# A change to a kernel

A Trainium2 kernel in Tile. Each change is traced through the code before it is run; then its result is given, and at the end why.

## The inputs

From the reference program:

~~~python
D_MODEL = 1024
BATCH = 1
SEQ = 1024
DEPTH = 2
HEAD_DIM = 64
D_MIX = D_MODEL
N_Q_HEADS = 8
N_KV_HEADS = 2
GQA_GROUP = N_Q_HEADS // N_KV_HEADS
ATTN_W = N_Q_HEADS * HEAD_DIM
KV_W = N_KV_HEADS * HEAD_DIM
N_SG_HEADS = 4
SG_W = N_SG_HEADS * HEAD_DIM
SG_CHUNK = 128
N_CONV_GROUPS = 4
CONV_W = N_CONV_GROUPS * HEAD_DIM
CONV_K = 3
D_FF = 2816
Q_BLOCK = 128
GRID_W = 64
ROPE_THETA = 10000.0
AXIS_DIM = HEAD_DIM // 2
EPS = 1e-6
PROJ_SPLITS = (ATTN_W, KV_W, KV_W, SG_W, SG_W, CONV_W, CONV_W, CONV_W)
PROJ_W = sum(PROJ_SPLITS)
kernel_name = "hybrid_parallel_heads_encoder"
_drawn_inputs = setup_inputs
def setup_inputs(seed: int = 0) -> dict:
    key = jax.random.key(seed)
    ks = jax.random.split(key, 16)
    f32 = jnp.float32
    nrm = lambda k, shape, s: jax.random.normal(k, shape, f32) * s
    res_scale = (2.0 * DEPTH) ** -0.5
    return {
        "x": jax.random.normal(ks[0], (BATCH, SEQ, D_MODEL), f32),
        "norm1_g": 1.0 + nrm(ks[1], (DEPTH, D_MODEL), 0.02),
        "w_in": nrm(ks[2], (DEPTH, D_MODEL, PROJ_W), D_MODEL ** -0.5),
        "q_norm_g": 1.0 + nrm(ks[3], (DEPTH, HEAD_DIM), 0.02),
        "k_norm_g": 1.0 + nrm(ks[4], (DEPTH, HEAD_DIM), 0.02),
        "sg_norm_g": 1.0 + nrm(ks[5], (DEPTH, SG_W), 0.02),
        "sg_w": nrm(ks[6], (DEPTH, N_SG_HEADS, SG_CHUNK, SG_CHUNK), 0.5 * SG_CHUNK ** -0.5),
        "sg_b": 1.0 + nrm(ks[7], (DEPTH, N_SG_HEADS, SG_CHUNK), 0.1),
        "conv_w": nrm(ks[8], (DEPTH, CONV_K, CONV_W), CONV_K ** -0.5),
        "w_out": nrm(ks[9], (DEPTH, D_MIX, D_MODEL), D_MIX ** -0.5 * res_scale),
        "norm2_g": 1.0 + nrm(ks[10], (DEPTH, D_MODEL), 0.02),
        "ffn_w_up": nrm(ks[11], (DEPTH, D_MODEL, 2 * D_FF), D_MODEL ** -0.5),
        "ffn_conv_w": nrm(ks[12], (DEPTH, CONV_K, 2 * D_FF), CONV_K ** -0.5),
        "ffn_w_down": nrm(ks[13], (DEPTH, D_FF, D_MODEL), D_FF ** -0.5 * res_scale),
    }
def setup_inputs(seed=0):
    import zlib
    import numpy as np
    out = dict(_drawn_inputs(seed))
    spreads = {}
    factors = {'norm1_g': 3.778,
     'q_norm_g': 32.478,
     'k_norm_g': 34.12,
     'sg_norm_g': 40.319,
     'norm2_g': 18.286,
     'sg_b': 4.008}
    for name, (base, spread) in spreads.items():
        noise = np.random.default_rng([zlib.crc32(name.encode()), seed]).standard_normal(out[name].shape)
        drawn = base * np.exp(spread * noise) if base else spread * noise
        out[name] = __import__('jax').numpy.asarray(drawn.astype(out[name].dtype))
    for name, factor in factors.items():
        out[name] = (out[name] * factor).astype(out[name].dtype)
    return out
~~~

## The kernel

This version passes the check below.

~~~python
from contextlib import ExitStack
import concourse.bass as bass
import concourse.tile as tile
from concourse import mybir
from concourse._compat import with_exitstack
from concourse.masks import make_identity
F32 = mybir.dt.float32
F32R = mybir.dt.float32r
AF = mybir.ActivationFunctionType
ALU = mybir.AluOpType
AX = mybir.AxisListType
P = 128
D = 1024
NT = 1024
NB = NT // P
KC = D // P
DFF = 2816
NFF = DFF // P
EPS = 1e-6
C_K, C_SU, C_CB, C_CC, C_CX = 512, 768, 1280, 1536, 1792
FILL = (4.0, 1.5, 3.0)
TAIL = 1
LAG = 2
SLOTS = (0, 1, 3, 4)
QSLOT = 5
CHUNKS = (2, 3, 3, 3)
DW = (("E3", "E4", "E8", "W3"), ("H4", "E3", "E4"), ("H2", "E8", "W3"), ("H4", "E3", "E4"))
DA = ("E0", "E1", "E2", "E5")
DRING = (
    "W1", "W4", "Z0", "Z1", "G0", "G2", "G3", "W2", "E6", "E7", "E9", "G6", "G7", "W0",
    "W5", "G4", "G1", "G5",
)
D_LO = "vpvp"
D_T = "p"
D_SUM = "vvvv"
D_FIN = "vvvvvvvv"
UPRING = ("E5", "E0", "E1", "E2", "E6", "E7", "E9", "G6", "G7")
GK = "W0"
assert 2 * sum(CHUNKS) == NFF
WO_RAW = ("E5", "G1", "G0", "W1")
WO_H = "aaaa"
WO_L = "vpvp"
PRE = 16.0
CW0 = ("E8", "E1", "W0")
KVLEAD = 1
SGB = 3
QT0 = KVLEAD + 7
CWE = ("p", "p")
class Trunk:
    def __init__(self, ctx, tc, ins, out):
        self.tc, self.nc, self.out = tc, tc.nc, out
        self.i = ins
        nc = self.nc
        self.sb = ctx.enter_context(tc.tile_pool(name="sb", bufs=1))
        self.sm = ctx.enter_context(tc.tile_pool(name="sm", bufs=1))
        self.ps = ctx.enter_context(
            tc.tile_pool(name="ps", bufs=2, space=bass.MemoryType.PSUM)
        )
        self.n = 0
        self.ident = self.sm.tile([P, P], F32, tag="ident", name="ident")
        make_identity(nc, self.ident)
        self.identr = self.sm.tile([P, P], F32R, tag="identr", name="identr")
        nc.vector.tensor_copy(self.identr, self.ident)
        self.mhalf = self.sm.tile([P, 8], F32, tag="mhalf", name="mhalf")
        nc.gpsimd.memset(self.mhalf, -0.5)
        self.accn = 0
        self.splitn = 0
    def name(self, s):
        self.n += 1
        return f"{s}_{self.n}"
    def slot(self, tag, shape, dt=F32):
        return self.sb.tile([P] + list(shape), dt, tag=tag, name=self.name(tag))
    def S(self, tag, shape=(1024,), dt=F32):
        return self.slot(tag, shape, dt)
    def small(self, tag, shape, dt=F32, bufs=2):
        return self.sm.tile(list(shape), dt, tag=tag, bufs=bufs, name=self.name(tag))
    def big(self, dt=F32):
        return self.ps.tile([P, 1024], dt, tag="big", bufs=2, name=self.name("big"))
    def acc(self, kind=None, dt=F32):
        if kind is None:
            kind = ("pa", "po", "pa", "pf")[self.accn % 4]
            self.accn += 1
        return self.ps.tile(
            [P, 512], dt, tag=kind, bufs=2 if kind == "pa" else 1, name=self.name(kind)
        )
    def copy(self, eng, out, in_):
        nc = self.nc
        if eng == "a":
            nc.scalar.activation(out, in_, AF.Copy)
        elif eng == "v":
            nc.vector.tensor_copy(out, in_)
        else:
            nc.gpsimd.tensor_scalar(
                out=out, in0=in_, scalar1=1.0, scalar2=1.0, op0=ALU.mult, op1=ALU.mult
            )
    def split(self, h, l, src, eh, el):
        self.copy(eh, h, src)
        e = self.nc.vector if el == "v" else self.nc.gpsimd
        e.tensor_tensor(out=l, in0=src, in1=h.bitcast(F32), op=ALU.subtract)
    def rstd(self, ss, n, width=1, tag=""):
        ms = self.small("ms" + tag, [P, width], bufs=2)
        self.nc.gpsimd.tensor_scalar(
            out=ms, in0=ss, scalar1=1.0 / n, scalar2=EPS, op0=ALU.mult, op1=ALU.add
        )
        r = self.small("rs" + tag, [P, width], bufs=3)
        self.nc.gpsimd.tensor_tensor(out=r, in0=ms, in1=self.mhalf[:, 0:width], op=ALU.pow)
        return r
    def mm3(self, out, lh, ll, rh, rl, start, stop):
        mm = self.nc.tensor.matmul
        mm(out, lh, rh, start=start, stop=False)
        mm(out, lh, rl, start=False, stop=False)
        mm(out, ll, rh, start=False, stop=stop)
    def wpiece(self, src, raw, h, l, eh="p", el="p"):
        sh = list(src.shape[1:])
        w = self.S(raw, sh)
        self.nc.sync.dma_start(w, src)
        th, tl = self.S(h, sh, F32R), self.S(l, sh, F32R)
        self.split(th, tl, w, eh, el)
        return th, tl
    def consts(self, L):
        nc, i = self.nc, self.i
        raw = self.S("W4", [2, P])
        nc.gpsimd.memset(raw, 0.0)
        fw = i["ffn_conv_w"][L]
        for k in range(2):
            nc.sync.dma_start(
                raw[44 * k : 44 * k + 44, 0, :], fw[k].rearrange("(m c) -> m c", c=P)
            )
        nc.sync.dma_start(raw[0:44, 1, :], fw[2].rearrange("(m c) -> m c", c=P))
        nc.sync.dma_start(
            raw[88:94, 0, :], i["conv_w"][L].rearrange("k (j c) -> (k j) c", c=P)
        )
        nc.sync.dma_start(raw[94:98, 0, :], i["sg_b"][L])
        pt = self.acc()
        for j in range(2):
            nc.tensor.transpose(pt[:, j * P : (j + 1) * P], raw[:, j, :], self.ident)
        cst = self.small("cst", [P, 172], bufs=1)
        nc.vector.tensor_copy(cst, pt[:, 0:172])
        self.cst = cst
        half = self.small("csth", [P, 3, 22], bufs=1)
        for k, o in enumerate((22, 66, 150)):
            nc.vector.tensor_scalar_mul(half[:, k, :], cst[:, o : o + 22], 0.5)
        self.csth = half
        gs = self.small("gs", [P, 384], bufs=1)
        nc.sync.dma_start(gs[:, 0:64], i["q_norm_g"][L].partition_broadcast(P))
        nc.sync.dma_start(gs[:, 64:128], i["k_norm_g"][L].partition_broadcast(P))
        nc.sync.dma_start(gs[:, 128:384], i["sg_norm_g"][L].partition_broadcast(P))
        self.gs = gs
    def fcw(self, m, k):
        if m >= NFF:
            return self.csth[:, k, m - NFF : m - NFF + 1]
        o = (0, 44, 128)[k] + m
        return self.cst[:, o : o + 1]
    def ropetabs(self):
        nc = self.nc
        cs = self.S("W4", [2, 8, 64])
        nc.sync.dma_start(cs[:, 0], self.i["cos_tab"].rearrange("(b p) c -> p b c", p=P))
        nc.sync.dma_start(cs[:, 1], self.i["sin_tab"].rearrange("(b p) c -> p b c", p=P))
        res = []
        for n, tag in ((0, "Z0"), (1, "Z1")):
            g = self.gs[:, n * 64 : n * 64 + 64]
            if n == 0:
                g2 = self.small("gq", [P, 64], bufs=1)
                nc.vector.tensor_scalar_mul(g2, g, 0.125)
                g = g2
            t = self.slot(tag, [2, 8, 64])
            nc.vector.tensor_tensor(
                out=t[:, 0], in0=cs[:, 0], in1=g.unsqueeze(1).to_broadcast([P, 8, 64]),
                op=ALU.mult,
            )
            gv = g.rearrange("p (x s f) -> p x s f", x=2, s=2)
            tv = t[:, 1].rearrange("p b (x s f) -> p b x s f", x=2, s=2)
            sv = cs[:, 1].rearrange("p b (x s f) -> p b x s f", x=2, s=2)
            for x in range(2):
                for s in range(2):
                    nc.vector.tensor_tensor(
                        out=tv[:, :, x, s, :],
                        in0=sv[:, :, x, s, :],
                        in1=gv[:, x, 1 - s, :].unsqueeze(1).to_broadcast([P, 8, 16]),
                        op=ALU.mult,
                    )
            res.append(t)
        self.qtab, self.ktab = res
    def load_g(self, g, tag):
        t = self.slot(tag, [D])
        self.nc.sync.dma_start(t, g.partition_broadcast(P))
        return t
    def alloc_hT(self):
        tags = [p[hl] for hl in range(2) for p in self.hreg]
        return [self.slot(t, [KC, 512], F32R) for t in tags]
    def norm_a(self, b, xt, g, tags):
        nc = self.nc
        xs = self.S(tags[b % 2])
        ss = self.small("ss", [P, 1], bufs=4)
        nc.scalar.activation(xs, xt, AF.Square, accum_out=ss)
        r = self.rstd(ss, D, tag="x")
        nc.vector.scalar_tensor_tensor(
            out=xs, in0=xt, scalar=r, in1=g, op0=ALU.mult, op1=ALU.mult
        )
        return xs
    def norm_b(self, b, xs, hT):
        nc = self.nc
        pt = self.big()
        for k in range(KC):
            nc.tensor.transpose(
                pt[:, k * P : (k + 1) * P], xs[:, k * P : (k + 1) * P], self.ident
            )
        h, l = hT[b // 4], hT[2 + b // 4]
        s = slice((b % 4) * P, (b % 4 + 1) * P)
        pv = pt.rearrange("p (k t) -> p k t", k=KC)
        self.nc.scalar.activation(h[:, :, s], pv, AF.Copy)
        nc.vector.tensor_tensor(
            out=l[:, :, s], in0=pv, in1=h[:, :, s].bitcast(F32), op=ALU.subtract
        )
    def hblk(self, hT, b, k):
        s = slice((b % 4) * P, (b % 4 + 1) * P)
        return hT[b // 4][:, k, s], hT[2 + b // 4][:, k, s]
    def tok_mm(self, acc, hT, b, W, kper):
        for k in range(KC):
            lh, ll = self.hblk(hT, b, k)
            wh, wl = W[k // kper]
            self.mm3(acc, lh, ll, wh[:, k % kper, :], wl[:, k % kper, :], k == 0, k == KC - 1)
    def chan_mm_steps(self, acc, hT, half, W):
        wh, wl = W
        mm = self.nc.tensor.matmul
        for k in range(KC):
            h, l = hT[half][:, k, :], hT[2 + half][:, k, :]
            for j, (a, b) in enumerate(((wh, h), (wh, l), (wl, h))):
                mm(acc, a[:, k, :], b, start=k + j == 0, stop=k == KC - 1 and j == 2)
                if k < KC - 1 or j < 2:
                    yield
    def chan_mm(self, acc, hT, half, W):
        wh, wl = W
        for k in range(KC):
            self.mm3(
                acc, wh[:, k, :], wl[:, k, :], hT[half][:, k, :], hT[2 + half][:, k, :],
                k == 0, k == KC - 1,
            )
    def w_cols(self, L, c0, n):
        return self.i["w_in"][L][:, c0 : c0 + n].rearrange("(k p) c -> p k c", p=P)
    def load_wsv(self, L, js=range(4)):
        v = self.w_cols(L, C_SU, 512)
        raws = ("E8", "E9", "G6", "W0") if L == 0 else ("E8", "E9", "E8", "E9")
        for j in js:
            self.wsv[j] = self.wpiece(
                v[:, 2 * j : 2 * j + 2, :], raws[j], f"E{j}", f"E{4 + j}",
                *(("a", "v") if L == 0 and j % 2 == 0 else ("p", "p")),
            )
    def susv(self, L, b, hT):
        nc = self.nc
        if b % 4 == 0:
            self.su[b // 4] = self.S(f"G{b // 4}", [4, 256])
            self.vnh[b // 4] = self.S(f"G{2 + b // 4}", [4, 256], F32R)
            self.vnl[b // 4] = self.S(f"G{4 + b // 4}", [4, 256], F32R)
        acc = self.acc()
        self.tok_mm(acc, hT, b, self.wsv, 2)
        nc.scalar.activation(self.su[b // 4][:, b % 4, :], acc[:, 0:256], AF.Copy)
        vn = self.S("W5", [256])
        ss = self.small("ssv", [P, 1], bufs=2)
        nc.scalar.activation(vn, acc[:, 256:512], AF.Square, accum_out=ss)
        r = self.rstd(ss, 256, tag="v")
        nc.vector.scalar_tensor_tensor(
            out=vn, in0=acc[:, 256:512], scalar=r, in1=self.gs[:, 128:384],
            op0=ALU.mult, op1=ALU.mult,
        )
        self.split(self.vnh[b // 4][:, b % 4, :], self.vnl[b // 4][:, b % 4, :], vn, "p", "p")
    def load_sgw(self, L):
        nc = self.nc
        ws = self.S("W4", [4, P])
        nc.sync.dma_start(ws, self.i["sg_w"][L].rearrange("h p q -> p h q"))
        pt = self.acc()
        for h in range(4):
            nc.tensor.transpose(pt[:, h * P : (h + 1) * P], ws[:, h, :], self.ident)
        t = self.S("W2", [2, 4, P], F32R)
        pv = pt.rearrange("p (h q) -> p h q", h=4)
        nc.scalar.activation(t[:, 0], pv, AF.Copy)
        nc.vector.tensor_tensor(out=t[:, 1], in0=pv, in1=t[:, 0].bitcast(F32), op=ALU.subtract)
        self.wst = t
    def sg_half(self, half):
        nc = self.nc
        for h in range(4):
            acc = self.acc()
            av = acc[:, 0:256].rearrange("p (n c) -> p n c", c=64)
            cs = slice(h * 64, h * 64 + 64)
            self.mm3(
                av, self.wst[:, 0, h, :], self.wst[:, 1, h, :],
                self.vnh[half][:, :, cs], self.vnl[half][:, :, cs], True, True,
            )
            u = self.su[half][:, :, cs]
            nc.vector.scalar_tensor_tensor(
                out=u, in0=av, scalar=self.cst[:, 94 + h : 95 + h], in1=u,
                op0=ALU.add, op1=ALU.mult,
            )
        B = self.S(("E2", "W2")[half], [2, 512])
        for kc in range(2):
            acc = self.acc()
            for n in range(4):
                nc.tensor.transpose(
                    acc[:, n * P : (n + 1) * P],
                    self.su[half][:, n, kc * P : (kc + 1) * P], self.ident,
                )
            nc.scalar.activation(B[:, kc, :], acc, AF.Copy)
        self.mB[half] = B
    def conv3(self, t, u, w):
        nc = self.nc
        nc.scalar.activation(t, u, AF.Copy, scale=w[1])
        nc.vector.scalar_tensor_tensor(
            out=t[:, 1:NT], in0=u[:, 0 : NT - 1], scalar=w[0], in1=t[:, 1:NT],
            op0=ALU.mult, op1=ALU.add,
        )
        nc.vector.scalar_tensor_tensor(
            out=t[:, 0 : NT - 1], in0=u[:, 1:NT], scalar=w[2], in1=t[:, 0 : NT - 1],
            op0=ALU.mult, op1=ALU.add,
        )
    def cw_load(self, L, c0, n):
        return self.wpiece(
            self.w_cols(L, c0, P), "E5" if n else CW0[0], ("G6", "G7")[n % 2] if n else CW0[1],
            ("W0", "W3")[n % 2] if n else CW0[2], *(CWE if n == 0 else ("p", "p")),
        )
    def conv_steps(self, L, hT):
        nc = self.nc
        order = [(j, c) for j in range(2) for c in (C_CC, C_CX, C_CB)]
        self.mC = [None, None]
        W = {0: self.cw_load(L, order[0][1], 0)}
        for n, (j, c) in enumerate(order):
            if n + 1 < len(order):
                j2, c2 = order[n + 1]
                W[n + 1] = self.cw_load(L, c2 + j2 * P, n + 1)
            if c == C_CC:
                cc = self.S("G1")
            elif c == C_CX:
                t = self.mC[j] = self.S(("Z0", "Z1")[j])
            for half in range(2):
                s = slice(half * 512, half * 512 + 512)
                pm = self.acc("pf")
                yield from self.chan_mm_steps(pm, hT, half, W[n])
                if c == C_CC:
                    nc.scalar.activation(cc[:, s], pm, AF.Copy)
                elif c == C_CX:
                    nc.vector.tensor_tensor(out=cc[:, s], in0=pm, in1=cc[:, s], op=ALU.mult)
                    if half == 1:
                        w = [self.cst[:, 88 + 2 * k + j : 89 + 2 * k + j] for k in range(3)]
                        self.conv3(t, cc, w)
                else:
                    nc.vector.tensor_tensor(out=t[:, s], in0=pm, in1=t[:, s], op=ALU.mult)
                yield
    def load_kvw(self, L):
        v = self.w_cols(L, C_K, 256)
        self.kvw = [
            self.wpiece(v[:, 4 * j : 4 * j + 4, :], ("E8", "E9")[j], ("G6", "G7")[j],
                        ("W0", "W3")[j], "a", "v")
            for j in range(2)
        ]
    def load_qw(self, L):
        v = self.w_cols(L, 0, 512)
        h, l = (self.slot(t, [KC, 512], F32R) for t in self.xreg)
        for j in range(4):
            raw = self.S(("E8", "E9")[j % 2], [2, 512])
            self.nc.sync.dma_start(raw, v[:, 2 * j : 2 * j + 2, :])
            s = slice(2 * j, 2 * j + 2)
            self.split(h[:, s], l[:, s], raw, "pa"[j % 2], "pv"[j % 2])
        self.qw = [(h, l)]
    def rope(self, dst, acc, nh, tab, b, tmp):
        nc = self.nc
        w = nh * 64
        a3 = acc[:, 0:w].rearrange("p (h c) -> p h c", c=64)
        t1 = tmp[:, 0, 0:w].rearrange("p (h c) -> p h c", c=64)
        t2 = tmp[:, 1, 0:w].rearrange("p (h c) -> p h c", c=64)
        nc.scalar.activation(t2, a3, AF.Square)
        ss = self.small("ssq", [P, 8], bufs=2)
        nc.vector.tensor_reduce(out=ss[:, 0:nh], in_=t2, op=ALU.add, axis=AX.X)
        r = self.rstd(ss[:, 0:nh], 64, nh)
        C = tab[:, 0, b, :].unsqueeze(1).to_broadcast([P, nh, 64])
        nc.vector.tensor_tensor(out=t1, in0=a3, in1=C, op=ALU.mult)
        a5 = acc[:, 0:w].rearrange("p (g s f) -> p g s f", s=2, f=16)
        t5 = tmp[:, 1, 0:w].rearrange("p (g s f) -> p g s f", s=2, f=16)
        S = tab[:, 1, b, :].rearrange("p (x s f) -> p x s f", s=2, f=16)
        for s in range(2):
            for x in range(2):
                nc.vector.tensor_tensor(
                    out=t5[:, x::2, s, :], in0=a5[:, x::2, 1 - s, :],
                    in1=S[:, x, s, :].unsqueeze(1).to_broadcast([P, nh, 16]), op=ALU.mult,
                )
        nc.vector.tensor_tensor(out=t1, in0=t1, in1=t2, op=ALU.add)
        nc.gpsimd.tensor_tensor(
            out=dst.rearrange("p (h c) -> p h c", c=64), in0=t1,
            in1=r.unsqueeze(2).to_broadcast([P, nh, 64]), op=ALU.mult,
        )
    def kv_block(self, b, hT):
        nc = self.nc
        if b % 4 == 0:
            for g in range(2):
                self.kT[g][b // 4] = self.S(("E9", "W1", "W4", "W5")[2 * g + b // 4], [2, 512], F32R)
            self.V[b // 4] = self.S(("E3", "E4")[b // 4], [4, 2, 2, 64], F32R)
        acc = self.acc("pa")
        self.tok_mm(acc[:, 0:256], hT, b, self.kvw, 4)
        av = acc[:, 128:256].rearrange("p (g c) -> p g c", c=64)
        V = self.V[b // 4]
        nc.scalar.activation(V[:, b % 4, :, 0, :], av, AF.Copy)
        nc.vector.tensor_tensor(
            out=V[:, b % 4, :, 1, :], in0=av, in1=V[:, b % 4, :, 0, :].bitcast(F32),
            op=ALU.subtract,
        )
        kr = self.small("kr", [P, 128], bufs=2)
        if b == 0:
            self.ktmp = self.S("E5", [4, 2, 128])
        tmp = self.ktmp[:, b % 4]
        self.rope(kr, acc, 2, self.ktab, b, tmp)
        if b == 0:
            self.kcat = self.S("E0", [2, 2, 2, 2, 64], F32R)
        kc = self.kcat[:, b % 2]
        k3 = kr.rearrange("p (g c) -> p g c", c=64)
        kb = k3.unsqueeze(2).to_broadcast([P, 2, 2, 64])
        self.split(kc[:, :, 0], kc[:, :, 1], kb, "a", "v")
        pt = self.acc(("po", "pf")[b % 2], dt=F32R)
        kf = kc.rearrange("p g l d c -> p (g l) (d c)")
        for j in range(4):
            nc.tensor.transpose(pt[:, j * P : (j + 1) * P], kf[:, j, :], self.identr)
        for g in range(2):
            nc.scalar.activation(
                self.kT[g][b // 4][:, :, (b % 4) * P : (b % 4 + 1) * P],
                pt[:, g * 256 : g * 256 + 256].rearrange("p (l t) -> p l t", l=2), AF.Copy,
            )
    def q_block(self, b, hT):
        if b % 2 == 0:
            self.q[b // 2] = self.S(f"G{2 + b // 2}", [2, 512])
        acc = self.big()[:, 0:512]
        self.tok_mm(acc, hT, b, self.qw, 8)
        tmp = self.S(f"E{6 + b % 2}", [2, 512])
        self.rope(self.q[b // 2][:, b % 2, :], acc, 8, self.qtab, b, tmp)
    def q_transpose(self, b):
        nc = self.nc
        q = self.q[b // 2][:, b % 2, :]
        pt = self.big()[:, 0:512]
        for j in range(4):
            nc.tensor.transpose(
                pt[:, j * P : (j + 1) * P], q[:, j * P : (j + 1) * P], self.ident
            )
        pv = pt.rearrange("p (j t) -> p j t", j=4)
        qT = self.S("G0", [4, 2, P], F32R)
        for e in range(2):
            src = pv[64 * e : 64 * e + 64]
            h = qT[0:64, :, e, :]
            nc.scalar.activation(h, src, AF.Copy)
            nc.vector.tensor_tensor(
                out=qT[64:128, :, e, :], in0=src, in1=h.bitcast(F32), op=ALU.subtract
            )
        self.qT = qT.rearrange("p j e t -> p (j e) t")
    def ring(self):
        self.phn += 1
        return f"E{6 + self.phn % 3}"
    def att_scores(self, u, r, pu):
        nc = self.nc
        g = u % 2
        S = self.big()
        for half in range(2):
            o = S[:, half * 512 : half * 512 + 512]
            q = self.qT[:, 4 * g + r, :]
            nc.tensor.matmul(o, q, self.kT[g][half][:, 0, :], start=True, stop=False)
            nc.tensor.matmul(o, q, self.kT[g][half][:, 1, :], start=False, stop=True)
        nm = self.small("nm", [P, 1], bufs=4)
        nc.vector.tensor_reduce(out=nm, in_=S, op=ALU.max, axis=AX.X, negate=True)
        sm = self.small("sm", [P, 1], bufs=4)
        p = pu[:, r, :]
        nc.scalar.activation(p, S, AF.Exp, bias=nm, accum_out=sm)
        rv = self.small("rv", [P, 1], bufs=4)
        nc.vector.reciprocal(rv, sm)
        nc.gpsimd.tensor_scalar(
            out=p, in0=p, scalar1=rv, scalar2=1.0, op0=ALU.mult, op1=ALU.mult
        )
    def att_T(self, kc, pu):
        nc = self.nc
        pt = self.acc("pa")
        for r in range(4):
            nc.tensor.transpose(
                pt[:, r * P : (r + 1) * P], pu[:, r, kc * P : (kc + 1) * P], self.ident
            )
        hl = self.S(self.ring(), [2, 512], F32R)
        nc.scalar.activation(hl[:, 0, :], pt, AF.Copy)
        nc.vector.tensor_tensor(
            out=hl[:, 1, :], in0=pt, in1=hl[:, 0, :].bitcast(F32), op=ALU.subtract
        )
        return hl
    def att_PV(self, u, kc, O, hl):
        v = self.V[kc // 4][:, kc % 4, u % 2].rearrange("p l c -> p (l c)")
        self.nc.tensor.matmul(O, v, hl[:, 0, :], start=kc == 0, stop=False)
        self.nc.tensor.matmul(O, v, hl[:, 1, :], start=False, stop=kc == 7)
    def att_out(self, u, O):
        nc = self.nc
        b, g = u // 2, u % 2
        th = b // 4
        if b % 4 == 0:
            self.mA[th][g] = self.S((("E0", "E1"), ("G2", "G3"))[th][g], [2, 512])
        Ov = O.rearrange("p (j e t) -> p j e t", j=2, e=2)
        tmp = self.small("ot", [P, 2, P], bufs=2)
        s = slice((b % 4) * P, (b % 4 + 1) * P)
        A = self.mA[th][g]
        nc.scalar.activation(tmp[0:64], Ov[64:128, :, 0, :], AF.Copy)
        nc.scalar.activation(tmp[64:128], Ov[0:64, :, 1, :], AF.Copy)
        nc.vector.tensor_tensor(out=A[0:64, :, s], in0=Ov[0:64, :, 0, :], in1=tmp[0:64], op=ALU.add)
        nc.vector.tensor_tensor(
            out=A[64:128, :, s], in0=Ov[64:128, :, 1, :], in1=tmp[64:128], op=ALU.add
        )
    def attention(self, filler):
        NU = 2 * NB
        due = PRE
        prev = None
        left = []
        for u in range(NU + 2):
            if u < NU:
                pu = self.slot(self.xreg[u % 2], [4, 1024])
            O, hls = None, []
            for kc in range(8):
                if u == 0:
                    while due >= 1:
                        next(filler, None)
                        due -= 1
                if 0 < u <= NU:
                    hls.append(self.att_T(kc, prev))
                if u < NU and kc in SLOTS:
                    self.att_scores(u, SLOTS.index(kc), pu)
                if u % 2 == 1 and u < NU - 1 and kc == QSLOT:
                    self.q_transpose(u // 2 + 1)
                if u <= NU:
                    due += FILL[0] if u == 0 else FILL[2] if u == NU else FILL[1]
                while due >= 1:
                    next(filler, None)
                    due -= 1
                if left:
                    self.att_PV(*left.pop(0))
                    if not left:
                        self.att_out(u - 2, O0)
                if 0 < u <= NU and kc >= LAG:
                    O = O or self.acc("po")
                    self.att_PV(u - 1, kc - LAG, O, hls[kc - LAG])
            if 0 < u <= NU:
                for kc in range(8 - LAG, 8 - TAIL):
                    self.att_PV(u - 1, kc, O, hls[kc])
                left = [(u - 1, kc, O, hls[kc]) for kc in range(8 - TAIL, 8)]
                O0 = O
                if not left:
                    self.att_out(u - 1, O)
            prev = pu
    def load_wo0(self, L):
        v = self.i["w_out"][L][:, 0:512].rearrange("(k p) c -> p k c", p=P)
        T = [self.slot(t, [2, 4, 512], F32R) for t in self.xreg]
        raws = []
        for j in range(4):
            raw = self.S(WO_RAW[j], [2, 512])
            k = (4, 6, 0, 2)[j]
            self.nc.sync.dma_start(raw, v[:, k : k + 2, :])
            raws.append(raw)
        for j in range(4):
            t, s = T[j // 2], slice(2 * (j % 2), 2 * (j % 2) + 2)
            self.split(t[:, 0, s, :], t[:, 1, s, :], raws[j], WO_H[j], WO_L[j])
        self.wo0 = [(t[:, 0], t[:, 1]) for t in (T[1], T[0])]
    def load_wo1(self, L):
        v = self.i["w_out"][L][:, 512:1024].rearrange("(k p) c -> p k c", p=P)
        raws = []
        for j in range(4):
            raw = self.S(("E5", "E8", "E3", "E4")[j], [2, 512])
            self.nc.sync.dma_start(raw, v[:, 2 * j : 2 * j + 2, :])
            raws.append(raw)
        self.wo1 = []
        for j in range(4):
            th = self.S(("E9", "W1", "W4", "W5")[j], [2, 512], F32R)
            tl = self.S(("G4", "G0", "E6", "E7")[j], [2, 512], F32R)
            self.split(th, tl, raws[j], "pa"[j % 2], "pv"[j % 2])
            self.wo1.append((th, tl))
    def out_proj(self, b, half):
        nc = self.nc
        th = b // 4
        s = slice((b % 4) * P, (b % 4 + 1) * P)
        t = slice(b * P, (b + 1) * P)
        n = b % 2
        mh = self.S(("G6", "G7")[n], [8, P], F32R)
        ml = self.S(("W0", "W3")[n], [8, P], F32R)
        srcs = [
            (slice(4, 6), self.mB[th][:, :, s]), (6, self.mC[0][:, t]), (7, self.mC[1][:, t]),
            (slice(0, 2), self.mA[th][0][:, :, s]), (slice(2, 4), self.mA[th][1][:, :, s]),
        ]
        for k, src in srcs:
            self.split(mh[:, k, :], ml[:, k, :], src, "a", "p")
        acc = self.acc()
        W, kper = (self.wo0, 4) if half == 0 else (self.wo1, 2)
        for n, k in enumerate([4, 5, 6, 7, 0, 1, 2, 3]):
            wh, wl = W[k // kper]
            self.mm3(
                acc, mh[:, k, :], ml[:, k, :], wh[:, k % kper, :], wl[:, k % kper, :], n == 0, n == 7
            )
        xv = self.x[b][:, half * 512 : half * 512 + 512]
        nc.vector.tensor_tensor(out=xv, in0=acc, in1=xv, op=ALU.add)
    def norm2_alloc(self):
        self.raw = [self.slot(t, [KC, 512]) for t in self.hreg[0]]
        self.A = {n: self.slot(t, [2, 4, 512], F32R) for n, t in zip(("11", "12"), self.xreg)}
    def norm2_b(self, b, xs):
        nc = self.nc
        pt = self.big()
        for k in range(KC):
            nc.tensor.transpose(
                pt[:, k * P : (k + 1) * P], xs[:, k * P : (k + 1) * P], self.ident
            )
        pv = pt.rearrange("p (k t) -> p k t", k=KC)
        s = slice((b % 4) * P, (b % 4 + 1) * P)
        nc.scalar.activation(self.raw[b // 4][:, :, s], pv, AF.Copy)
        if b == 4:
            self.A["22"] = self.slot(self.xo[0], [2, 4, 512], F32R)
        for n, k in (("11", 0), ("12", 4)) if b < 4 else (("22", 4),):
            h, l = self.A[n][:, 0, :, s], self.A[n][:, 1, :, s]
            self.split(h, l, pv[:, k : k + 4, :], "a", "v")
    def norm2_s(self, b):
        nc = self.nc
        s = slice((b % 4) * P, (b % 4 + 1) * P)
        a11, a12 = self.raw[0][:, 0:4, s], self.raw[0][:, 4:8, s]
        a21, a22 = self.raw[1][:, 0:4, s], self.raw[1][:, 4:8, s]
        tt = nc.vector.tensor_tensor
        tt(out=a22, in0=a21, in1=a22, op=ALU.add)
        tt(out=a21, in0=a11, in1=a21, op=ALU.subtract)
        tt(out=a11, in0=a22, in1=a11, op=ALU.subtract)
        tt(out=a12, in0=a12, in1=a11, op=ALU.subtract)
    def norm2_end(self):
        r0, r1 = self.raw
        for n, src, where, els in (
            ("S3", r1[:, 0:4], ("G0", "G2", "G3", "W2"), "vp"),
            ("S1", r1[:, 4:8], self.xo[1], "vp"),
            ("S2", r0[:, 0:4], ("W1", "W4", "Z0", "Z1"), "vv"),
            ("S4", r0[:, 4:8], ("W5", "G4", "G1", "G5"), "vp"),
        ):
            if isinstance(where, str):
                t = self.A[n] = self.slot(where, [2, 4, 512], F32R)
                for k in (0, 2):
                    self.split(t[:, 0, k : k + 2], t[:, 1, k : k + 2], src[:, k : k + 2], "a", els[k // 2])
            else:
                t = self.A[n] = [self.S(w, [2, 512], F32R) for w in where]
                for k in range(2):
                    self.split(t[k], t[2 + k], src[:, 2 * k : 2 * k + 2], "a", els[k])
    def a_op(self, n, k):
        t = self.A[n]
        if isinstance(t, list):
            return t[k // 2][:, k % 2, :], t[2 + k // 2][:, k % 2, :]
        return t[:, 0, k, :], t[:, 1, k, :]
    def up_prep(self, L, f):
        nc = self.nc
        raws = []
        for j, m in enumerate((f, NFF + f)):
            v = self.i["ffn_w_up"][L][:, m * P : (m + 1) * P].rearrange("(k p) c -> p k c", p=P)
            w = self.S(("E3", "E4", "E8", "W3")[(2 * f + j) % 4], [KC, P])
            nc.sync.dma_start(w, v)
            raws += [w[:, 0:4], w[:, 4:8]]
        b11, b21, b12, b22 = raws
        B = {}
        def split(n, src, el="p"):
            t = self.S(UPRING[self.wun % len(UPRING)], [2, 4, P], F32R)
            self.wun += 1
            self.split(t[:, 0], t[:, 1], src, "a", el)
            B[n] = t
        def sub(out, a, b):
            nc.gpsimd.tensor_tensor(out=out, in0=a, in1=b, op=ALU.subtract)
        split("11", b11, "v")
        sub(b11, b12, b11)
        split("T1", b11)
        sub(b11, b22, b11)
        split("T2", b11, "v")
        split("21", b21)
        sub(b12, b22, b12)
        split("T3", b12, "v")
        split("22", b22)
        sub(b21, b21, b11)
        split("T4", b21)
        return B
    def block_mm(self, out, a, B, first, last):
        mm = self.nc.tensor.matmul
        for k in range(4):
            h, l = self.a_op(a, k)
            wh, wl = B[:, 0, k, :], B[:, 1, k, :]
            for j, (w, x) in enumerate(((wh, h), (wh, l), (wl, h))):
                mm(
                    out, w, x, start=first and k + j == 0, stop=k == 3 and j == 2,
                    skip_group_check=True,
                )
    def up_tile(self, f, B):
        nc = self.nc
        tmp = self.slot(self.hreg[0][1 - f % 2], [4, 1024])
        ug, uv, tg, tv = (tmp[:, n, :] for n in range(4))
        lo, hi = slice(0, 512), slice(512, 1024)
        p1, u1, p5 = tg[:, lo], tv[:, lo], tv[:, hi]
        add = lambda out, ps, sb: nc.vector.tensor_tensor(out=out, in0=ps, in1=sb, op=ALU.add)
        cp = lambda out, ps: nc.scalar.activation(out, ps, AF.Copy)
        u, c2, c5 = (self.acc(t) for t in ("pa", "po", "pf"))
        self.block_mm(u, "11", B["11"], True, False)
        cp(p1, u)
        self.block_mm(c5, "S1", B["T1"], True, False)
        cp(p5, c5)
        self.block_mm(u, "S2", B["T2"], False, False)
        cp(u1, u)
        self.block_mm(c2, "12", B["21"], True, True)
        add(ug[:, lo], c2, p1)
        self.block_mm(u, "S3", B["T3"], False, False)
        add(uv[:, hi], u, p5)
        self.block_mm(c5, "S4", B["22"], False, True)
        add(uv[:, lo], c5, u1)
        self.block_mm(u, "22", B["T4"], False, True)
        cp(ug[:, hi], u)
        cv, cg = self.big(), self.big()
        self.conv3(cv, uv, [self.fcw(NFF + f, k) for k in range(3)])
        self.conv3(cg, ug, [self.fcw(f, k) for k in range(3)])
        nc.scalar.activation(ug, cg, AF.Tanh, scale=0.5)
        nc.vector.scalar_tensor_tensor(
            out=tg, in0=ug, scalar=1.0, in1=cg, op0=ALU.add, op1=ALU.mult
        )
        if f % 2 == 0:
            self.gk = self.S(GK)
            nc.vector.tensor_tensor(out=self.gk, in0=cv, in1=tg, op=ALU.mult)
            nc.sync.dma_start(self.gdram[f // 2][:, 0, :], self.gk[:, lo])
            return
        nc.vector.tensor_tensor(out=tv, in0=cv, in1=tg, op=ALU.mult)
        a11, a21, a12, a22 = self.gk[:, lo], self.gk[:, hi], tv[:, lo], tv[:, hi]
        s3, s2, s1, s4 = (tmp[:, n // 2, (n % 2) * 512 : (n % 2) * 512 + 512] for n in range(4))
        for e, o, p, q, op in (
            (0, s3, a11, a21, ALU.subtract), (1, s1, a21, a22, ALU.add),
            (2, s2, s1, a11, ALU.subtract), (3, s4, a12, s2, ALU.subtract),
        ):
            self.vp(D_SUM[e]).tensor_tensor(out=o, in0=p, in1=q, op=op)
        nc.sync.dma_start(self.gdram[f // 2][:, 5:7, :], tv.rearrange("p (a c) -> p a c", a=2))
        nc.sync.dma_start(
            self.gdram[f // 2][:, 1:5, :], tmp[:, 0:2, :].rearrange("p n (a c) -> p (n a) c", a=2)
        )
    def vp(self, e):
        return self.nc.vector if e == "v" else self.nc.gpsimd
    def down_w(self, L, c, i0):
        W = []
        for tag in DW[c]:
            if tag[0] == "H":
                t = self.slot(tag, [4, D])
                W += [t[:, n, :] for n in range(4)]
            else:
                W.append(self.S(tag))
        for n, w in enumerate(W):
            f = 2 * i0 + n
            self.nc.sync.dma_start(w, self.i["ffn_w_down"][L][f * P : (f + 1) * P, :])
        lo, hi = slice(0, 512), slice(512, 1024)
        return [(W[2 * n][:, lo], W[2 * n][:, hi], W[2 * n + 1][:, lo], W[2 * n + 1][:, hi])
                for n in range(len(W) // 2)]
    def down_split(self, src):
        t = self.S(DRING[self.drn % len(DRING)], [2, 512], F32R)
        self.drn += 1
        self.split(t[:, 0], t[:, 1], src, "a", D_LO[self.drn % len(D_LO)])
        return t
    def down_ops(self, c, i0, W, m, G):
        sub = lambda o, p, q: self.vp(D_T).tensor_tensor(out=o, in0=p, in1=q, op=ALU.subtract)
        ops = []
        for n, (b11, b12, b21, b22) in enumerate(W):
            if m % 2 == 0:
                w = min(2, 7 - m)
                G[n] = self.S(DA[self.dan % len(DA)], [2, 512])
                self.dan += 1
                self.nc.sync.dma_start(G[n][:, 0:w], self.gdram[i0 + n][:, m : m + w, :])
            if m == 1:
                sub(b11, b12, b11)
                sub(b12, b22, b12)
            elif m == 2:
                sub(b12, b22, b11)
            elif m == 6:
                sub(b21, b21, b12)
            a = self.down_split(G[n][:, m % 2])
            ops.append((a, self.down_split((b11, b12, b12, b11, b22, b21, b21)[m])))
        return ops
    def down_chunk(self, L, c, i0, W, store):
        nc = self.nc
        first, last = c == 0, c + 1 == len(CHUNKS)
        x0, x1 = self.xt
        lo, hi = slice(0, 512), slice(512, 1024)
        dst = [self.Y[0], self.Y[1], self.Y[2], self.Y[3], x0[:, :, hi], x0[:, :, lo], x1[:, :, lo]]
        G = {}
        for m in range(7):
            ops = self.down_ops(c, i0, W, m, G)
            for h in range(2):
                kind = self.dpn % 4
                self.dpn += 1
                if kind % 2 == 0:
                    t = self.big()
                    banks = [t[:, lo], t[:, hi]]
                else:
                    banks = [self.acc(k) for k in (("pa", "pa"), ("po", "pf"))[kind // 2]]
                for j, o in enumerate(banks):
                    s = slice((2 * h + j) * P, (2 * h + j + 1) * P)
                    for n, (a, b) in enumerate(ops):
                        self.mm3(o, a[:, 0, s], a[:, 1, s], b[:, 0], b[:, 1], n == 0, n == len(ops) - 1)
                if kind % 2 == 0:
                    parts = [(t.rearrange("p (j c) -> p j c", j=2), dst[m][:, 2 * h : 2 * h + 2])]
                else:
                    parts = [(banks[j], dst[m][:, 2 * h + j]) for j in range(2)]
                for src, d in parts:
                    if first and m < 4:
                        nc.scalar.activation(d, src, AF.Copy)
                    else:
                        nc.vector.tensor_tensor(out=d, in0=src, in1=d, op=ALU.add)
                if last:
                    s = slice(2 * h, 2 * h + 2)
                    y1, y4, y3, y5 = (y[:, s] for y in self.Y)
                    x11, x12, x21, x22 = x0[:, s, lo], x0[:, s, hi], x1[:, s, lo], x1[:, s, hi]
                    todo = {
                        0: [(x11, y1, 0)],
                        2: [(y3, y1, 1), (x12, y3, 2), (y4, y3, 3), (x21, y4, 4), (x22, y4, 5)],
                        3: [(x12, y5, 6), (x22, y5, 7)],
                    }
                    for d, y, e in todo.get(m, ()):
                        self.vp(D_FIN[e]).tensor_tensor(out=d, in0=d, in1=y, op=ALU.add)
                    if store is not None and m >= 5:
                        for b in (2 * h, 2 * h + 1):
                            b += 4 * (m - 5)
                            nc.sync.dma_start(store[b], self.x[b])
    def alloc_x(self, tags):
        t = [self.slot(tag, [4, D]) for tag in tags]
        self.xt = t
        self.x = [t[b // 4][:, b % 4, :] for b in range(NB)]
    def load_x(self, b, src):
        self.nc.sync.dma_start(self.x[b], src[b])
    def run(self, depth):
        nc, i = self.nc, self.i
        xin = i["x"][0].rearrange("(b p) d -> b p d", p=P)
        xout = self.out[0].rearrange("(b p) d -> b p d", p=P)
        gdram = self.tc.dram_tile([NFF // 2, P, 7, 512], F32, name="gdram")
        self.gdram = [gdram[n] for n in range(NFF // 2)]
        self.xreg, self.hreg = ("H0", "H1"), [("H2", "H3"), ("H4", "H5")]
        for L in range(depth):
            if L == 0:
                self.alloc_x(self.xreg)
            hT = self.alloc_hT()
            self.su, self.vnh, self.vnl = [0, 0], [0, 0], [0, 0]
            self.mB, self.mA = [0, 0], [[0, 0], [0, 0]]
            self.kT, self.V, self.q = [[0, 0], [0, 0]], [0, 0], [0] * 4
            self.phn = self.wun = 0
            self.wsv = [None] * 4
            if L > 0:
                g1 = self.load_g(i["norm1_g"][L], "W1")
                self.load_wsv(L)
                self.consts(L)
            xs = [None] * NB
            for b in range(NB + 2):
                if b < NB:
                    if L == 0:
                        self.load_x(b, xin)
                        if b == 0:
                            g1 = self.load_g(i["norm1_g"][L], "W1")
                            self.load_wsv(L, (0, 1))
                        elif b == 1:
                            self.load_wsv(L, (2, 3))
                            self.consts(L)
                    xs[b] = self.norm_a(b, self.x[b], g1, ("Z0", "Z1"))
                if 0 <= b - 1 < NB:
                    self.norm_b(b - 1, xs[b - 1], hT)
                if 0 <= b - 2 < NB:
                    self.susv(L, b - 2, hT)
            self.load_kvw(L)
            self.load_sgw(L)
            self.load_qw(L)
            self.ropetabs()
            if L > 0:
                for b in range(NB):
                    nc.sync.dma_start(xout[b], self.x[b])
            self.sg_half(0)
            for n in range(NB + KVLEAD):
                if n < NB:
                    self.kv_block(n, hT)
                if n == SGB:
                    self.sg_half(1)
                if n >= KVLEAD:
                    self.q_block(n - KVLEAD, hT)
                if n == QT0:
                    self.q_transpose(0)
            filler = self.conv_steps(L, hT)
            with self.tc.manual_schedule(engines={mybir.EngineType.PE}):
                self.attention(filler)
                for _ in filler:
                    pass
            self.load_wo0(L)
            self.xo = self.hreg[1]
            self.alloc_x(self.xo)
            for b in range(NB):
                self.load_x(b, xin if L == 0 else xout)
            self.load_wo1(L)
            for b in range(NB):
                self.out_proj(b, 0)
            g2 = self.load_g(i["norm2_g"][L], "E8")
            self.norm2_alloc()
            B = {}
            for b in range(NB + 2):
                if b < NB:
                    self.out_proj(b, 1)
                    nc.sync.dma_start(xout[b], self.x[b])
                if 0 <= b - 1 < NB:
                    xs[b - 1] = self.norm_a(b - 1, self.x[b - 1], g2, ("G1", "G5"))
                if 0 <= b - 2 < NB:
                    self.norm2_b(b - 2, xs[b - 2])
                    if b - 2 >= 4:
                        self.norm2_s(b - 2)
            self.norm2_end()
            B[0] = self.up_prep(L, 0)
            for f in range(NFF):
                if f + 1 < NFF:
                    B[f + 1] = self.up_prep(L, f + 1)
                self.up_tile(f, B.pop(f))
            self.alloc_x(self.xreg)
            for b in range(NB):
                self.load_x(b, xout)
            self.drn = self.dan = self.dpn = 0
            i0, nxt = 0, self.down_w(L, 0, 0)
            ya, yb = (self.slot(t, [2, 4, 512]) for t in ("H3", "H5"))
            self.Y = [ya[:, 0], ya[:, 1], yb[:, 0], yb[:, 1]]
            for c, size in enumerate(CHUNKS):
                W, i1 = nxt, i0 + size
                if c + 1 < len(CHUNKS):
                    nxt = self.down_w(L, c + 1, i1)
                self.down_chunk(L, c, i0, W, xout if L == depth - 1 else None)
                i0 = i1
@with_exitstack
def trunk(ctx: ExitStack, tc: tile.TileContext, ins, out, depth):
    Trunk(ctx, tc, ins, out).run(depth)
_INS = [
    "x", "norm1_g", "w_in", "q_norm_g", "k_norm_g", "sg_norm_g", "sg_w", "sg_b", "conv_w",
    "w_out", "norm2_g", "ffn_w_up", "ffn_conv_w", "ffn_w_down",
]
_OUTS = [((1, 1024, 1024), "float32")]
def _rope_tables():
    import numpy as np
    f = np.float32
    inv = (f(1.0) / np.power(f(10000.0), np.arange(16, dtype=f) * f(2) / f(32))).astype(f)
    t = np.arange(NT)
    cos, sin = [], []
    for pos in (t // 64, t % 64):
        a = (pos.astype(f)[:, None] * inv[None, :]).astype(np.float64)
        c, s = np.cos(a).astype(f), np.sin(a).astype(f)
        cos += [c, c]
        sin += [-s, s]
    return np.concatenate(cos, 1), np.concatenate(sin, 1)
def kernel(**inputs):
    import numpy as _np
    import concourse.bacc as _bacc
    import concourse.tile as _tile
    from concourse import mybir as _mybir
    from concourse.bass_utils import run_bass_kernel_spmd as _run
    nc = _bacc.Bacc("TRN2", target_bir_lowering=False, num_devices=1)
    arrays, aps = {}, {}
    data = {n: _np.ascontiguousarray(inputs[n]) for n in _INS}
    data["cos_tab"], data["sin_tab"] = _rope_tables()
    for name, a in data.items():
        arrays[f"in_{name}_dram"] = a
        aps[name] = nc.dram_tensor(
            f"in_{name}_dram", a.shape, _mybir.dt.from_np(a.dtype), kind="ExternalInput"
        ).ap()
    out = nc.dram_tensor(
        "out_0_dram", _OUTS[0][0], _mybir.dt.from_np(_np.dtype(_OUTS[0][1])), kind="ExternalOutput"
    ).ap()
    with _tile.TileContext(nc, schedule_with_timeline_sim=True) as tc:
        trunk(tc, aps, out, inputs["w_in"].shape[0])
    r = _run(nc, [arrays], core_ids=[0])
    return r.results[0]["out_0_dram"]
~~~

## The check

Each version is built for the chip and then run in the instruction-level simulator with its race detector on. The run must end, and the outputs must be finite and agree with the reference within bounds. A version can fail by a data race, a semaphore race, a deadlock, NaN or inf, wrong values, a read of memory that it has not written, or a refusal by the build. The simulator fills memory that was never written with NaN and refuses most reads of bytes that still belong to an earlier tile. Tile gives a tile its slot at its first write; tiles of one tag take their slots in the order in which the code first writes them, while other ready work may be reordered; a deadlock over slots is found when the kernel is built. The race detector takes semaphore waits and drains, with what follows from them, as order. Queue order serves between TensorE's matmuls and transposes, except in the row-tile case below; on another engine it does not order a compute instruction's write after an earlier compute instruction's read, whatever the distance. It also counts as data races, when nothing orders them, two engines on one PSUM bank and 32-partition quadrant, reads included; two matmuls from different row tiles of one tiling mode into one bank and quadrant; and two Pool instructions in which different Q7 cores both read or both write the same 16 partitions, the cores being counted from each operand's start partition. A wait on an engine's compute instruction covers its earlier compute instructions. Most reads of SBUF or PSUM bytes last written under another tensor's name are refused, padding included.

## Change 1, to the kernel above

~~~diff
--- before.py
+++ after.py
@@ -34,7 +34,7 @@
 D_T = "p"
 D_SUM = "vvvv"
 D_FIN = "vvvvvvvv"
-UPRING = ("E5", "E0", "E1", "E2", "E6", "E7", "E9", "G6", "G7")
+UPRING = ("E0", "E1", "E2", "E5", "E6", "E7", "E9", "G6", "G7")
 GK = "W0"
 assert 2 * sum(CHUNKS) == NFF
 WO_RAW = ("E5", "G1", "G0", "W1")
@@ -621,9 +621,9 @@
     def norm2_end(self):
         r0, r1 = self.raw
         for n, src, where, els in (
-            ("S3", r1[:, 0:4], ("G0", "G2", "G3", "W2"), "vp"),
             ("S1", r1[:, 4:8], self.xo[1], "vp"),
             ("S2", r0[:, 0:4], ("W1", "W4", "Z0", "Z1"), "vv"),
+            ("S3", r1[:, 0:4], ("G0", "G2", "G3", "W2"), "vp"),
             ("S4", r0[:, 4:8], ("W5", "G4", "G1", "G5"), "vp"),
         ):
             if isinstance(where, str):
@@ -639,35 +639,36 @@
         if isinstance(t, list):
             return t[k // 2][:, k % 2, :], t[2 + k // 2][:, k % 2, :]
         return t[:, 0, k, :], t[:, 1, k, :]
-    def up_prep(self, L, f):
-        nc = self.nc
+    def up_load(self, L, f):
         raws = []
         for j, m in enumerate((f, NFF + f)):
             v = self.i["ffn_w_up"][L][:, m * P : (m + 1) * P].rearrange("(k p) c -> p k c", p=P)
             w = self.S(("E3", "E4", "E8", "W3")[(2 * f + j) % 4], [KC, P])
-            nc.sync.dma_start(w, v)
+            self.nc.sync.dma_start(w, v)
             raws += [w[:, 0:4], w[:, 4:8]]
+        return raws
+    def up_split(self, src, el="p"):
+        t = self.S(UPRING[self.wun % len(UPRING)], [2, 4, P], F32R)
+        self.wun += 1
+        self.split(t[:, 0], t[:, 1], src, "a", el)
+        return t
+    def up_prep(self, f, raws, B):
         b11, b21, b12, b22 = raws
-        B = {}
-        def split(n, src, el="p"):
-            t = self.S(UPRING[self.wun % len(UPRING)], [2, 4, P], F32R)
-            self.wun += 1
-            self.split(t[:, 0], t[:, 1], src, "a", el)
-            B[n] = t
         def sub(out, a, b):
-            nc.gpsimd.tensor_tensor(out=out, in0=a, in1=b, op=ALU.subtract)
-        split("11", b11, "v")
+            self.nc.gpsimd.tensor_tensor(out=out, in0=a, in1=b, op=ALU.subtract)
+        if not B:
+            B["11"] = self.up_split(b11, "v")
         sub(b11, b12, b11)
-        split("T1", b11)
+        B["T1"] = self.up_split(b11)
         sub(b11, b22, b11)
-        split("T2", b11, "v")
-        split("21", b21)
+        B["T2"] = self.up_split(b11, "v")
+        if "21" not in B:
+            B["21"] = self.up_split(b21)
         sub(b12, b22, b12)
-        split("T3", b12, "v")
-        split("22", b22)
+        B["T3"] = self.up_split(b12, "v")
+        B["22"] = self.up_split(b22)
         sub(b21, b21, b11)
-        split("T4", b21)
-        return B
+        B["T4"] = self.up_split(b21)
     def block_mm(self, out, a, B, first, last):
         mm = self.nc.tensor.matmul
         for k in range(4):
@@ -678,22 +679,39 @@
                     out, w, x, start=first and k + j == 0, stop=k == 3 and j == 2,
                     skip_group_check=True,
                 )
-    def up_tile(self, f, B):
-        nc = self.nc
-        tmp = self.slot(self.hreg[0][1 - f % 2], [4, 1024])
+    def up_ahead(self, f, raws):
+        B = {"11": self.up_split(raws[0], "v"), "21": self.up_split(raws[1], "v")}
+        u, c2 = self.acc("pa"), self.acc(("po", "pf")[f])
+        self.block_mm(u, "11", B["11"], True, False)
+        self.block_mm(c2, "12", B["21"], True, True)
+        if f == 0:
+            self.p1 = self.S(GK)
+        p1 = self.p1[:, f * 512 : f * 512 + 512]
+        self.nc.scalar.activation(p1, u, AF.Copy)
+        return B, u, c2, p1
+    def up_tile(self, f, B, ahead=None):
+        nc = self.nc
+        if f < 2:
+            self.tmp[f] = self.slot(self.hreg[0][1 - f], [4, 1024])
+        tmp = self.tmp[f % 2]
         ug, uv, tg, tv = (tmp[:, n, :] for n in range(4))
         lo, hi = slice(0, 512), slice(512, 1024)
-        p1, u1, p5 = tg[:, lo], tv[:, lo], tv[:, hi]
+        p1, p5, u1 = tg[:, lo], tg[:, hi], tv[:, lo]
         add = lambda out, ps, sb: nc.vector.tensor_tensor(out=out, in0=ps, in1=sb, op=ALU.add)
         cp = lambda out, ps: nc.scalar.activation(out, ps, AF.Copy)
-        u, c2, c5 = (self.acc(t) for t in ("pa", "po", "pf"))
-        self.block_mm(u, "11", B["11"], True, False)
-        cp(p1, u)
+        if ahead:
+            u, c2, p1 = ahead
+            c5 = self.big()[:, lo] if f == 0 else self.acc("po")
+        else:
+            u, c2, c5 = (self.acc(t) for t in ("pa", "po", "pf"))
+            self.block_mm(u, "11", B["11"], True, False)
+            cp(p1, u)
         self.block_mm(c5, "S1", B["T1"], True, False)
         cp(p5, c5)
         self.block_mm(u, "S2", B["T2"], False, False)
         cp(u1, u)
-        self.block_mm(c2, "12", B["21"], True, True)
+        if not ahead:
+            self.block_mm(c2, "12", B["21"], True, True)
         add(ug[:, lo], c2, p1)
         self.block_mm(u, "S3", B["T3"], False, False)
         add(uv[:, hi], u, p5)
@@ -709,7 +727,7 @@
             out=tg, in0=ug, scalar=1.0, in1=cg, op0=ALU.add, op1=ALU.mult
         )
         if f % 2 == 0:
-            self.gk = self.S(GK)
+            self.gk = tv if f == 0 else self.S(GK)
             nc.vector.tensor_tensor(out=self.gk, in0=cv, in1=tg, op=ALU.mult)
             nc.sync.dma_start(self.gdram[f // 2][:, 0, :], self.gk[:, lo])
             return
@@ -882,9 +900,9 @@
             self.load_wo1(L)
             for b in range(NB):
                 self.out_proj(b, 0)
-            g2 = self.load_g(i["norm2_g"][L], "E8")
+            g2 = self.load_g(i["norm2_g"][L], "E5")
             self.norm2_alloc()
-            B = {}
+            ahead, raws, self.tmp = [], {}, [None, None]
             for b in range(NB + 2):
                 if b < NB:
                     self.out_proj(b, 1)
@@ -895,12 +913,19 @@
                     self.norm2_b(b - 2, xs[b - 2])
                     if b - 2 >= 4:
                         self.norm2_s(b - 2)
+                if b - 2 in (5, 6):
+                    f = len(ahead)
+                    raws[f] = self.up_load(L, f)
+                    ahead.append(self.up_ahead(f, raws[f]))
             self.norm2_end()
-            B[0] = self.up_prep(L, 0)
+            B = {0: ahead[0][0], 1: ahead[1][0]}
+            self.up_prep(0, raws[0], B[0])
             for f in range(NFF):
                 if f + 1 < NFF:
-                    B[f + 1] = self.up_prep(L, f + 1)
-                self.up_tile(f, B.pop(f))
+                    if f + 1 >= 2:
+                        raws[f + 1], B[f + 1] = self.up_load(L, f + 1), {}
+                    self.up_prep(f + 1, raws.pop(f + 1), B[f + 1])
+                self.up_tile(f, B.pop(f), ahead[f][1:] if f < 2 else None)
             self.alloc_x(self.xreg)
             for b in range(NB):
                 self.load_x(b, xout)
~~~

### Trace

1. Hunks in diff order.
 - `UPRING` order becomes E0, E1, E2, E5, E6, E7, E9, G6, G7 (same nine tags).
 - `norm2_end`: the "S3" row moves behind "S1" and "S2".
 - `up_prep` is divided into `up_load` (tags E3/E4, E8/W3), `up_split` (ring) and `up_prep(f, raws, B)`.
 - New `up_ahead`: two ring tiles, PSUM "pa" plus "po" or "pf", and `self.p1` in W0.
 - `up_tile`: persistent `self.tmp` in H3/H2, `p5` moved to `tg[:, hi]`, `ahead` operands, `c5` from "big" or "po".
 - `self.gk = tv` at f=0.
 - `run`: g2 moves from E8 to E5; `up_ahead` runs at b-2 = 5 and 6; the feed-forward loop is rewired.

2. Are the operands of `up_ahead` complete at b=7? It reads `self.A["11"]` and `self.A["12"]`. These are written by `for n, k in (("11", 0), ("12", 4)) if b < 4`, so at b-2 = 0..3, all 512 columns by b=5. `norm2_s` changes only `self.raw`, while the splits of A11 and A12 are separate tiles in H0/H1. Both are whole before the first early matmul.

3. Which weights does it use? `raws` is [w0 0:4, w0 4:8, w1 0:4, w1 4:8], unpacked as b11, b21, b12, b22. So raws[0] is b11 and raws[1] is b21, matching "11" and "21". `up_prep` later overwrites b11 by `sub(b11, b12, b11)`, coded after the early split, a write after read inside one tile that the dependency tracking sees. For f=0 and 1, `if not B` is false and "21" is in B, so neither is rebuilt. For f>=2, B is {} and the order 11, T1, T2, 21, T3, 22, T4 is the old one.

4. Tags at b=7. `up_load(0)` takes E3, E4: the earlier holders are the wo1 raws, whose last readers are the splits in `load_wo1`. The ring takes E0 and E1: `mA[0]`, last read by `out_proj(3, 1)` at b=3. W0 for p1: `out_proj` uses W0 for even b, last at b=6. All readers are coded earlier.

5. Tags at b=8. `up_load(1)` takes E8 and W3. Is E8 still g2? No, g2 is now in E5, and E8 was last a wo1 raw. W3 was `ml` of `out_proj(7, 1)` at b=7. The ring takes E2 (`mB[0]`, last read at b=3) and E5. E5 holds g2, whose last reader is `norm_a(7, ...)`, at b=8. In the loop body `norm_a(b - 1)` stands before `if b - 2 in (5, 6)`, so the last reader precedes the new tile's first write; there is no cycle.

6. Ring counts: wun 0,1 = E0,E1; 2,3 = E2,E5; `up_prep(0)` makes five: T1 E6, T2 E7, T3 E9, 22 G6, T4 G7. E6, E7, E9 were wo1 pieces, and G6, G7 `mh`, all last read at b=7. `up_prep(1)`: T1 E0, T2 E1, T3 E2, 22 E5; their old holders were read only in `up_ahead`. Then T4 lands on E6, held by T1 of f=0, whose reader `block_mm(c5, "S1", B["T1"]...)` is coded later. Can this lock? That matmul needs S1, c5 and T1 of f=0, none made from T4 of f=1. The engines may carry the other ready work first, so E6 frees. For a middle pair, f=2 starts at wun 14 and seven tiles against nine slots give the same kind of wait: the later holder waits on matmuls of the previous tile only.

7. PSUM. At f=0 u takes one "pa" slot and c2 takes "po"; at f=1 u takes the second "pa" and c2 "pf". Does anything ask for these banks before release? After b=7 no `out_proj` remains, and `norm2_b(6)`, `norm2_b(7)` use "big". `up_tile(0)` takes no acc, its c5 being `self.big()[:, lo]`. The following cv takes the other big slot; cg needs c5's slot, freed by `add(uv[:, lo], c5, u1)`, which feeds cv and is coded before it. `up_tile(1)` takes "po", freed by `add(ug[:, lo], c2, p1)` of f=0. At f=2 "pa", "po", "pf" are asked in turn, all with past readers. No cycle of slots.

8. Accumulation flags. u starts with `first=True` in `up_ahead`, then S2, S3 and "22" run without it in the same bank. The Trainium skill's PSUM page says a `first_mm` clears the has_written bits of the whole bank on the quadrants written, so another group's `first_mm` in that bank would destroy the sum while it is open. Each of u0, u1, c2_0, c2_1 has a bank of its own, and c5 of f=0 has the low bank of a two-bank tile alone. The partial sum stands intact until `up_tile`. ACT's copy to p1 and PE's later S2 on that bank meet inside one tile, so the dependency tracking separates them.

9. p1: f=0 writes W0 columns 0:512 and f=1 writes 512:1024, both before the adds. The next W0 tile is `self.S(GK)` at f=2, coded after `up_tile(1)`'s add. With `gk` at f=0 also in W0 the order would matter, but it is `tv`.

10. `self.gk = tv` at f=0: tv is `tmp[0][:, 3, :]`. u1 in `tv[:, lo]` was last read by the add before the convolutions. At f=1 `self.gk[:, lo]` and `[:, hi]` read H3 while `tmp` is H2, so the sums write elsewhere. At f=2 `cp(u1, u)` writes into the same H3 tile, after the reads of f=1 and the DMA to gdram; it is one tile object, so those are write-after-read pairs the tracking orders. Bytes and name are the same throughout.

11. H3 and H2 first writes: the tmp[0] first write is `cp(p5, c5)`, behind the release of raw[1] (readers S3, S1); tmp[1] is behind raw[0] (S2, S4). All are coded in `norm2_end`, before the loop. S1 in H5 replaces x[4..7], whose last reads are `norm_a(7)` and the xout DMA, also earlier. S2, S3, S4 use disjoint tags, so their new order has no slot effect. At f=21 the tmp tiles have their last access, then H2, H3 go to `down_w` and Y.

12. `p5 = tg[:, hi]` sits beside p1 in tg lo, or alone. Its last read is `add(uv[:, hi], u, p5)`, before tg is rewritten after Tanh. ug and uv halves are all written before conv3 reads 1024 columns. No NaN source appears.

13. Operands: Pool handles only SBUF subtracts and lows; PSUM is read by ACT and DVE. g2 in E5 is 4 KiB, the size of that slot. No tag grows.

14. Weighing: no fault was met. The riskiest new access is the early reuse of E5 by f=1's "21" while g2 lives there; `norm_a(b - 1, ...)` with b=8, standing before the `up_ahead` call, closes it. Next is the bank hold of u and c2, closed by the absence of any `acc()` between b=7 and the loop. The forecast is a pass with values formed as before.

Verdict before the run: it passes the check (chance of passing: 90 in 100).

### Result

The version passed the check. It also gave the right result on a Trainium2 chip.

## Why change 1 passed

A near version deadlocked:

~~~text
DeadlockException: Deadlock detected!
Tile E3_1012_5131 (needed by I-5132, InstDMACopy from kernel.py::647) is waiting for a slot of tag 'E3' of pool 'sb' (bufs=1); all of that tag's slots are held by E3_958_4806.
Tile E8_1025_5245 (needed by I-5246, InstDMACopy from kernel.py::647) is waiting for a slot of tag 'E8' of pool 'sb' (bufs=1); all of that tag's slots are held by E8_978_4931.
Tile E4_1013_5133 (needed by I-5134, InstDMACopy from kernel.py::647) is waiting for a slot of tag 'E4' of pool 'sb' (bufs=1); all of that tag's slots are held by E4_959_4808.
[cut]
~~~

From that version to this one:

~~~diff
--- before.py
+++ after.py
@@ -914,5 +914,5 @@
                     if b - 2 >= 4:
                         self.norm2_s(b - 2)
-                if b - 2 in (4, 6):
+                if b - 2 in (5, 6):
                     f = len(ahead)
                     raws[f] = self.up_load(L, f)
~~~

The bank hold is the weak place. `up_ahead` for f=0 keeps c2 in the only "po" slot until `add(ug[:, lo], c2, p1)` in `up_tile`. `if b - 2 in (5, 6)` starts it at b=7, after `out_proj(7, 1)` in the code.

With `(4, 6)` it starts at b=6. In layer 0, `acc()` without a kind is called 22 times before the output projections (`consts` 1, `susv` 8, `load_sgw` 1, `sg_half` 12). The call of `out_proj(7, 1)` therefore has index 37, and 37 % 4 = 1 gives "po". It waits for c2. The add that frees c2 writes H3, which is free only after `norm2_end` has read raw[1]. That needs `norm2_b(7)` and so `out_proj(7, 1)`: a cycle.

The printed message names E3, E4 and E8, not "po"; those are likely downstream. `up_prep(0)` puts "T1" in E6, a w_out piece that `out_proj(7, 1)` still reads, so the raws of the first tiles stay held and later `up_load` DMAs wait. The rule, one slot of "po" given in write order, comes from the code and the stated slot rule.

The trace in hindsight. The forecast was right. Step 7 decided it: "After b=7 no `out_proj` remains" is the protection, though the kind that call draws was not counted.

Step 6, "all last read at b=7": G6 is `mh` for even b, last read at b=6. Step 6, "matmuls of the previous tile only": with seven tiles over nine slots, the first two of each f from 3 on reuse slots of f-2, and at f=2 the first four do; wun 14 to 17 follow 5 to 8, T2, T3, 22 and T4 of f=0. Step 11, "At f=21 the tmp tiles have their last access": that holds for H2 only; f=21 uses `self.tmp[1]` and a `gk` in W0, so H3 has its last access at f=20. Step 14, "the absence of any `acc()` between b=7 and the loop": `up_ahead` at b=8 calls it twice, for "pa" and "pf".

The result settles the doubts on ring reuse and on E5 after g2.

To carry over. When matmuls are moved ahead of a loop's end and hold a PSUM tile for later code, count which kind each remaining rotating `acc()` call draws, and check that none needs the held single slot before its release.
